# A change to a kernel

A Trainium2 kernel in Tile. Each change is traced through the code before it is run; then its result is given, and at the end why.

## The inputs

From the reference program:

~~~python
D_MODEL = 2048
BATCH = 1
SEQ = 512
DEPTH = 1
CTX_LEN = 256
GRID_W = 64
N_DIR = 2
MIX_WIDTH = D_MODEL
GLA_HEADS = 4
GLA_WIDTH = MIX_WIDTH // 2
GLA_DV = GLA_WIDTH // GLA_HEADS
GLA_DK = GLA_DV // 2
GLA_LR = 16
GLA_NORMALIZER = 16.0
MLSTM_HEADS = 4
MLSTM_WIDTH = MIX_WIDTH - GLA_WIDTH
MLSTM_DV = MLSTM_WIDTH // MLSTM_HEADS
MLSTM_DK = MLSTM_DV // 2
CHUNK = 64
D_FF = 128 * ((8 * D_MODEL // 3 + 127) // 128)
CONV_K = 3
EPS = 1e-6
PROJ_SIZES = (GLA_HEADS * GLA_DK, GLA_HEADS * GLA_DK, GLA_WIDTH, GLA_WIDTH, GLA_LR,
              MLSTM_HEADS * MLSTM_DK, MLSTM_HEADS * MLSTM_DK, MLSTM_WIDTH, MLSTM_WIDTH,
              N_DIR * 2 * MLSTM_HEADS)
PROJ_WIDTH = sum(PROJ_SIZES)
PROJ_SPLITS = tuple(int(s) for s in np.cumsum(PROJ_SIZES)[:-1])
kernel_name = 'hymba_gla_mlstm_convffn_prefix_block'
_drawn_inputs = setup_inputs
def setup_inputs(seed: int = 0) -> dict:
    key = jax.random.key(seed)
    ks = jax.random.split(key, 20)
    f32 = jnp.float32
    L = DEPTH
    def nrm(k, shape, s):
        return jax.random.normal(k, shape, f32) * s
    gate_base = jnp.array([0.0, 3.0], f32)[None, None, :, None]
    return {
        'x': nrm(ks[0], (BATCH, SEQ, D_MODEL), 1.0),
        'c': nrm(ks[1], (BATCH, D_MODEL), 1.0),
        'ctx': nrm(ks[2], (BATCH, CTX_LEN, D_MODEL), 1.0),
        'c_ctx': nrm(ks[3], (D_MODEL,), 1.0),
        'w_mod': nrm(ks[4], (L, D_MODEL, 6 * D_MODEL), D_MODEL ** -0.5),
        'b_mod': nrm(ks[5], (L, 6 * D_MODEL), 0.01),
        'g_norm1': 1.0 + nrm(ks[6], (L, D_MODEL), 0.05),
        'g_norm2': 1.0 + nrm(ks[7], (L, D_MODEL), 0.05),
        'w_in': nrm(ks[8], (L, D_MODEL, PROJ_WIDTH), D_MODEL ** -0.5),
        'gla_w_lr': nrm(ks[9], (L, N_DIR, GLA_LR, GLA_HEADS * GLA_DK), GLA_LR ** -0.5),
        'gla_b_lr': nrm(ks[10], (L, N_DIR, GLA_HEADS * GLA_DK), 0.1),
        'mlstm_b_gate': gate_base + nrm(ks[11], (L, N_DIR, 2, MLSTM_HEADS), 0.1),
        'gla_g_norm': 1.0 + nrm(ks[12], (L, GLA_DV), 0.05),
        'mlstm_g_norm': 1.0 + nrm(ks[13], (L, MLSTM_DV), 0.05),
        'w_out': nrm(ks[14], (L, MIX_WIDTH, D_MODEL), MIX_WIDTH ** -0.5),
        'w_up': nrm(ks[15], (L, D_MODEL, 2 * D_FF), D_MODEL ** -0.5),
        'conv_w': nrm(ks[16], (L, CONV_K, CONV_K, D_FF), 1.0 / CONV_K),
        'conv_b': nrm(ks[17], (L, D_FF), 0.01),
        'w_down': nrm(ks[18], (L, D_FF, D_MODEL), D_FF ** -0.5),
        'g_final': 1.0 + nrm(ks[19], (D_MODEL,), 0.05),
    }
def setup_inputs(seed=0):
    import zlib
    import numpy as np
    out = dict(_drawn_inputs(seed))
    spreads = {}
    factors = {'b_mod': 2.802,
     'gla_b_lr': 2.848,
     'gla_g_norm': 3.113,
     'mlstm_g_norm': 4.485,
     'conv_b': 21.515}
    for name, (base, spread) in spreads.items():
        noise = np.random.default_rng([zlib.crc32(name.encode()), seed]).standard_normal(out[name].shape)
        drawn = base * np.exp(spread * noise) if base else spread * noise
        out[name] = __import__('jax').numpy.asarray(drawn.astype(out[name].dtype))
    for name, factor in factors.items():
        out[name] = (out[name] * factor).astype(out[name].dtype)
    return out
~~~

## The kernel

This version passes the check below. Parts that the changes do not touch are left out, as marked.

~~~python
from contextlib import ExitStack
import numpy as np
import concourse.bacc as bacc
import concourse.bass as bass
import concourse.tile as tile
from concourse import mybir
from concourse._compat import with_exitstack
from concourse.bass_utils import run_bass_kernel_spmd
F32 = mybir.dt.float32
F32R = mybir.dt.float32r
BF16 = mybir.dt.bfloat16
U8 = mybir.dt.uint8
# ... lines 13 to 15 left out
P = 128
HW = 256
D = 2048
KT = D // P
KP = KT // 2
T = 512
TJ = T // P
TC = 256
CJ = TC // P
H = 4
DK = 128
DV = 256
# ... lines 28 to 31 left out
SCALE = DK ** -0.5
DECAY = 1.0 / 16.0
OFF = 192
HEAD = 256
EVEN = (0,)
# ... lines 37 to 42 left out
C_SA = C_SEG + T
C_ID = C_SA + 96
C_ONE = C_ID + P
C_LO = C_ONE + 1
C_END = C_LO + 2
# ... lines 48 to 74 left out
def block_kernel(ctx: ExitStack, tc: tile.TileContext, a: dict, out: bass.AP):
    nc = tc.nc
    V, S, G, PE = nc.vector, nc.scalar, nc.gpsimd, nc.tensor
    def pool(stack, name, bufs=1, space=None, waits="pool"):
        if space is None:
            return stack.enter_context(tc.tile_pool(name=name, bufs=bufs, reuse_waits=waits))
        return stack.enter_context(tc.tile_pool(name=name, bufs=bufs, space=space, reuse_waits=waits))
    def sub(o, x, y):
        V.tensor_tensor(out=o, in0=x, in1=y, op=ALU.subtract)
    def mul(o, x, y):
        return V.tensor_tensor(out=o, in0=x, in1=y, op=ALU.mult).ins
    def add(o, x, y):
        V.tensor_tensor(out=o, in0=x, in1=y, op=ALU.add)
    cast = [None]
    def split(hi, lo, x):
        cast[0] = S.copy(hi, x).ins
        return V.tensor_tensor(out=lo, in0=x, in1=hi.bitcast(F32), op=ALU.subtract).ins
    pinned = [False]
    def mm(*args, **kw):
        ins = PE.matmul(*args, **kw)
        if pinned[0]:
            tc.keep_in_program_order(ins)
    def tr(*args):
        ins = PE.transpose(*args)
        if pinned[0]:
            tc.keep_in_program_order(ins)
    def mm3(o, ah, al, bh, bl, start, stop, **kw):
        mm(o, ah, bh, start=start, stop=False, **kw)
        mm(o, ah, bl, start=False, stop=False, **kw)
        mm(o, al, bh, start=False, stop=stop, **kw)
    keep = pool(ctx, "keep")
    cst = keep.tile([P, C_END + 4], F32, name="cst")
# ... lines 107 to 109 left out
    eps, gate_shift = cst[:, C_END : C_END + 1], cst[:, C_END + 1 : C_END + 4]
    modc = {n: keep.tile([P, KT], F32, name=f"mod{n}") for n in (2, 3, 4, 5)}
    V.memset(eps, EPS)
    yp = pool(ctx, "yp")
    st_a = ExitStack()
    wraw = pool(st_a, "wraw", 4)
    mod_raw = []
    mods_done = set()
    mod_turn = [0]
    crow = [None]
    whi = pool(st_a, "whi", 2)
    wlo = pool(st_a, "wlo", 2)
    actp = pool(st_a, "actp")
    st_p = ExitStack()
    psA = pool(st_p, "psA", 6, PSUM)
# ... lines 125 to 130 stand in the diff
    ones = cst[:, C_ONE : C_ONE + 1].to_broadcast([P, P])
    gn1, gn2, gnf, gnh = cols[:, 0:16], cols[:, 16:32], cols[:, 128:144], cols[:, 144:148]
    bmod = cols[:, 32:128]
    def acc(name, shape=(P, T)):
        return (banks8[0] if banks8 else psA).tile(list(shape), F32, name=name, tag="acc")
    def psb(name, shape=(P, T)):
        return banks8[0].tile(list(shape), F32, name=name, tag="acc") if banks8 else \
            psB.tile(list(shape), F32, name=name, tag="psb")
    def ytile(k, name, shape=(P, T), dtype=F32):
        return yp.tile(list(shape), dtype, name=name, tag=f"y{k}")
    def acttile(k, part, name):
        return actp.tile([P, T], F32R, name=name, tag=f"a{part}{k}")
    last_rsqrt = [None, None]
    def mean_rsqrt(s, n, v, t, o):
        S.activation(t, s, AF.Ln, scale=1.0 / n, bias=eps[0 : s.shape[0], :])
        V.tensor_scalar(out=v, in0=s, scalar1=1.0 / n, scalar2=EPS, op0=ALU.mult, op1=ALU.add)
        last_rsqrt[0] = S.activation(o, t, AF.Exp, scale=-0.5).ins
        V.scalar_tensor_tensor(out=t, in0=o, scalar=-0.5, in1=o, op0=ALU.mult, op1=ALU.mult)
        mul(t, t, v)
        last_rsqrt[1] = V.scalar_tensor_tensor(out=o, in0=t, scalar=1.5, in1=o, op0=ALU.add, op1=ALU.mult).ins
# ... lines 151 to 159 left out
    def load_raw(src, name, n=2, w=512):
        raw = wts[0].tile([P, n, w], F32, name=f"raw_{name}", tag="raw")
        nc.sync.dma_start(raw, src)
        return raw
    def shifted_tile(pl, shape, dtype, by, pad=0, **kw):
        n = int(np.prod(shape[1:]))
        x = pl.tile([shape[0], n + max(by, pad) // 4], dtype, **kw)[:, by // 4 : by // 4 + n]
        return x.rearrange("p (a b) -> p a b", b=shape[2]) if len(shape) == 3 else x
    def split_new(x, name, shape, at=1, by=0):
        pad = HEAD if wts[at] is whi else 0
        hi = shifted_tile(wts[at], [P, *shape], F32R, by, pad, name=f"hi_{name}", tag=f"hi{at}")
        lo = shifted_tile(wts[at + 1], [P, *shape], F32R, by, pad, name=f"lo_{name}", tag=f"lo{at}")
        parted[0] = split(hi, lo, x)
        return hi, lo
    def load_split(src, name, n=2, w=512, queue=(), by=0, at=1):
        raw = load_raw(src, name, n, w)
        with tc.high_priority(), behind(queue):
            parts = split_new(raw, name, (n, w), at, by)
        fill()
        return parts
    def behind(queue):
        stack = ExitStack()
        for ins in queue:
            stack.enter_context(tc.issue_after(ins))
        return stack
    def load_sums(src, name, queue=()):
        x = load_raw(src, name).rearrange("p a (b c) -> p (a b) c", c=HW)
        s = wts[5].tile([P, 4, HW], F32, name=f"sum_{name}", tag="sum")
        with tc.high_priority(), behind(queue):
            plain = split_new(x[:, 0:3, :], f"a{name}", (3, HW), 3)
            add(s[:, 0:2, :], x[:, 0:3:2, :], x[:, 3:4, :].to_broadcast([P, 2, HW]))
            add(s[:, 2, :], s[:, 1, :], x[:, 0, :])
            add(s[:, 3, :], s[:, 2, :], x[:, 1, :])
            sums = split_new(s, f"b{name}", (4, HW))
        return plain, sums
    def unit_steps(src, name, xh, xl, accs, kps=range(KP), queue={}, by=0):
        n = len(accs)
        for kp in kps:
            wh, wl = load_split(src[kp], f"{name}_{kp}", w=P * n, queue=queue.get(kp, ()), by=0 if kp in EVEN else by)
            for i in range(n):
                for kk in range(2):
                    k = 2 * kp + kk
                    mm3(accs[i], wh[:, kk, P * i : P * i + P], wl[:, kk, P * i : P * i + P],
                        xh[k], xl[k], k == 2 * kps[0], k == 2 * kps[-1] + 1)
                yield 1.36
    def unit(src, name, xh, xl, n=4):
        accs = [acc(f"{name}_{i}") for i in range(n)]
        for _ in unit_steps(src, name, xh, xl, accs):
# ... lines 208 to 213 left out
            while debt > 0:
                took = next(steps, None)
                if took is None:
                    debt = 0.0
                    break
                debt -= took
    def mod_load(region, n):
        raws = []
        for q in range(4):
# ... lines 223 to 235 stand in the diff
        return bank, rows
    def mod_cols(region, n, bank, rows):
        pt = bank[:, 256:512].rearrange("p (b c) -> p b c", b=2)
        for b in range(2):
            tr(pt[:, b, :], rows[:, P * b : P * b + P], ident)
        ks = slice(2 * n, 2 * n + 2)
        o = (scol if region == 1 else shcol)[:, ks, :]
        with tc.high_priority():
            V.tensor_reduce(out=o, in_=pt.rearrange("p b (g c) -> p b c g", g=4)[:, :, 0:2, :], axis=mybir.AxisListType.X,
                            op=ALU.add)
            finish_cols(region, n)
    def finish_cols(region, n):
        ks = slice(2 * n, 2 * n + 2)
        o = (scol if region == 1 else shcol)[:, ks, :]
        if region == 1:
            for k in (2 * n, 2 * n + 1):
                V.tensor_scalar(out=scol[:, k, :], in0=scol[:, k, :], scalar1=bp1[:, k : k + 1],
                                scalar2=gn1[:, k : k + 1], op0=ALU.add, op1=ALU.mult)
        else:
            add(o, o, bmod[:, ks].unsqueeze(2).to_broadcast([P, 2, 2]))
    def mod_tile(name):
        if mod_raw:
            return mod_raw[-1].tile([P, 2, T], F32, name=name, tag="raw")
        mod_turn[0] ^= 1
        return wtile(name, ("sc", "qi")[mod_turn[0]], 2, T)
    def mod_chunk(region, k, i):
        name = f"m{region}_{k}_{i}"
        raw = mod_tile(f"raw_{name}")
        nc.sync.dma_start(raw, a["w_mod2"][i, region - 2, k])
        x = raw.rearrange("p a b -> p (a b)")
        at = 2 * (KT * (region - 2) + k) + i
        with tc.issue_after(parted[0]):
            V.scalar_tensor_tensor(out=x, in0=x, scalar=1.0, in1=crow[0], op0=ALU.mult, op1=ALU.mult,
                                   accum_out=mtot[:, at : at + 1])
    def mod_end(region):
        mods_done.add(region)
# ... lines 272 to 280 left out
        crow[0] = accp.tile([P, KP * P], F32, name=f"crow{i}", tag="sums")
        spread(crow[0], i)
    both_rows = [None]
    def last_rows(i):
        both_rows[0] = hcp.tile([P, 2, KP * P], F32, name=f"rows{i}", tag="hc67")
        for n in range(2):
            spread(both_rows[0][:, n, :], 2 * n + i)
    def last_load(i, r):
        raws = []
        for n in range(2):
            raws.append(mraw.tile([P, KP * P], F32, name=f"raw_n{i}{r}{n}", tag="raw"))
            nc.sync.dma_start(raws[n], a["w_mod0"][i, r, n])
        return raws
    def last_sums(i, r, raws, step):
        n, c = step // 2, step % 2
        at = 8 * r + 4 * n + 2 * c + i
        o = raws[n] if c else tmp.tile([P, KP * P], BF16, name=f"none{i}{r}{n}", tag="sq")
        V.scalar_tensor_tensor(out=o, in0=raws[n], scalar=1.0, in1=both_rows[0][:, c, :], op0=ALU.mult,
                               op1=ALU.mult, accum_out=mtot[:, at : at + 1])
    def last_end():
        ks = slice(KT - 2, KT)
        m = mtot[:, 0:16].rearrange("p (r n c i) -> p r n c i", r=2, n=2, c=2)
        for r, o in enumerate((shcol, scol)):
            add(o[:, ks, :], m[:, r, :, :, 0], m[:, r, :, :, 1])
        finish_cols(0, KP - 1)
        finish_cols(1, KP - 1)
    def mod_fillers(regions):
        fillers.append(lambda: mod_row(0))
        for i in range(2):
            for region in regions:
                fillers.extend(lambda r=region, k=k, i=i: mod_chunk(r, k, i) for k in range(KT))
                if i:
                    fillers.append(lambda r=region: mod_end(r))
            if i == 0:
                fillers.extend([lambda: mod_row(1)] + [lambda: None] * 4)
    def project_chunk(kp, wh, wl, o, g, first=0, last=KT - 1):
        ks = list(enumerate((2 * kp, 2 * kp + 1)))
# ... lines 318 to 324 stand in the diff
                for kk, k in ks:
                    mm3(o[:, b, :], hx[0][k][:, js], hx[1][k][:, js], wh[:, kk, 256:], wl[:, kk, 256:],
                        k == first and b == 0, k == last, skip_group_check=True)
# ... lines 328 to 334 stand in the diff
            rate[0] = 1.25 if h > H else 0
            wh, wl = load_split(a["w_heads"][h, kp], f"h{h}_{kp}", by=OFF)
            for g in range(6):
                project_chunk(kp, wh, wl, banks[g], g)
                yield (1.36, 1.36, 1.44, 1.44, 1.04, 1.04)[g]
    def early_group(kp, g, w, sums):
        ps = psb(f"a1_{kp}_{g}", BANKS[g])
        project_chunk(kp, *w, ps, g, 2 * kp, 2 * kp + 1)
        o = old = sums[g]
        if g < 4 and kp in (0, EARLY):
            pl, tag = (actp, f"ah{KT - 4 + g}") if kp == 0 else (yp, f"y{4 + g}")
            o = sums[g] = pl.tile(list(BANKS[g]), F32, name=f"e{kp}_{g}", tag=tag)
        scale = SCALE if g == 0 else 1.0
        with tc.high_priority():
            if kp == 0:
                S.activation(o, ps, AF.Copy, scale=scale)
            else:
                return V.scalar_tensor_tensor(out=o, in0=ps, scalar=scale, in1=old, op0=ALU.mult, op1=ALU.add).ins
    def early_pair(w, sums):
        (wh, wl), ps = w, [psb(f"a1_0_{g}", BANKS[g]) for g in range(2)]
        for n, (ws, xs) in enumerate(((wh, hx[0]), (wl, hx[0]), (wh, hx[1]))):
            for k in range(2):
                for g in range(2):
                    mm(ps[g], ws[:, k, P * g : P * g + P], xs[k], start=(n == 0 and k == 0), stop=(n == 2 and k == 1))
        for g in range(2):
            sums[g] = actp.tile(list(BANKS[g]), F32, name=f"e0_{g}", tag=f"ah{KT - 4 + g}")
            with tc.high_priority():
                S.activation(sums[g], ps[g], AF.Copy, scale=SCALE if g == 0 else 1.0)
    early_both = []
    def silu_rows():
        cr = [tmp.tile([2 * KT, P], F32, name=f"cr{i}", tag="rows") for i in range(2)]
        nc.sync.dma_start(cr[0], a["c_row"])
        S.activation(cr[1], cr[0], AF.Exp, scale=-1.0)
        V.tensor_scalar(out=cr[1], in0=cr[1], scalar1=1.0, scalar2=None, op0=ALU.add)
# ... lines 369 to 420 stand in the diff
            what = turns.get((kp, half))
            if what and g < 4:
                last_sums(*what, lasts[what], g)
            if what == (1, 0) and g == 4:
                last_end()
# ... lines 426 to 446 stand in the diff
                    ins = modulate(kp + 1, "xc")
# ... lines 448 to 467 stand in the diff
    glr = states.tile([98, T + TC], F32R, name="glr")
    acol = states.tile([P, 2, CJ + TJ, H], F32, name="acol")
    thr = states.tile([P, 2, TJ, H], F32, name="thr")
    gcol = states.tile([P, 2, TJ, H], F32, name="gcol")
    wc = states.tile([P, 2, CJ + 2 * TJ - 2, H], F32, name="wc")
    pick = states.tile([96, 128], F32R, name="pick")
    negg = [states.tile([36, T], F32R, name=f"neg{p}") for p in "hl"]
    bg = states.tile([36, 16], F32, name="bg")[:, 0:2]
# ... lines 476 to 481 stand in the diff
    hc = ([], [])
    late_hc = []
    EARLY = 4
    st_0 = ExitStack()
    xp = pool(st_0, "xp")
    tmp = pool(st_0, "tmp0", 2)
    mraw = pool(st_0, "mraw", 7)
    cact = xp.tile([P, KT, 32], F32, name="cact")
    cv = xp.tile([P, 32], F32, name="cv")
    ce = xp.tile([P, 32], F32, name="ce")
    bp1 = xp.tile([P, KT], F32, name="bp1")
# ... lines 493 to 506 stand in the diff
    V.reciprocal(out=ce, in_=ce)
    V.memset(cact, 0.0)
    mul(cact[:, :, 0], cv[:, 0:16], ce[:, 0:16])
    mul(cact[:, :, 1], cv[:, 16:32], ce[:, 16:32])
    V.tensor_scalar(out=bp1, in0=bmod[:, 16:32], scalar1=1.0, scalar2=None, op0=ALU.add)
    def stream_rstd(xs, o, name, n):
        tot = xp.tile([P, T], F32, name=f"sq_{name}", tag="sqs")
        for k, x in enumerate(xs):
            if k == 0:
                sq = tot
            elif len(xs) == KT:
                tag = f"ah{1 + k}" if k < 11 else f"al{k - 9}"
                sq = actp.tile([P, T], F32, name=f"sq_{name}{k}", tag=tag)
            else:
                sq = tmp.tile([P, T], F32, name=f"sq_{name}{k}", tag="sq")
            S.activation(sq, x, AF.Square)
            if k:
                add(tot, tot, sq)
        ps = psb(f"ss_{name}", (P, n))
        for i in range(0, T, n):
            mm(ps, ones, tot[:, i : i + n], start=(i == 0), stop=(i + n == T))
        var = tmp.tile([P, n], F32, name=f"var_{name}", tag="sq")
# ... lines 529 to 534 stand in the diff
            return V.scalar_tensor_tensor(out=lo, in0=x, scalar=shcol[:, k, c : c + 1], in1=hi.bitcast(F32), op0=ALU.add,
                                          op1=ALU.subtract).ins
        ks = (2 * n, 2 * n + 1)
        for k in ks:
            if "x" in streams:
                V.scalar_tensor_tensor(out=xl[k], in0=xl[k], scalar=scol[:, k, 0:1], in1=rl, op0=ALU.mult, op1=ALU.mult)
            if "c" in streams:
# ... lines 542 to 559 stand in the diff
        for k in (2 * n, 2 * n + 1):
            if not 4 <= k < 8:
                S.activation(xl[k], xl[k], AF.Identity, bias=shcol[:, k, 0:1])
    pinned[0] = True
    first, early_sums = project_first()
    pinned[0] = False
    wsm = xp.tile([P, KT, 32], F32, name="wsm", tag="sqs")
    nc.sync.dma_start(wsm, a["w_small"])
    early_w = early_both[0][0:98, :, DK + DV :]
    nc.sync.dma_start(early_w, a["w_lr"][0])
    nc.sync.dma_start(bg, a["b_gate"])
    mskf = mraw.tile([P, len(LEVELS), P], F32, name="mskf", tag="raw")
    nc.sync.dma_start(mskf, a["masks"])
    V.tensor_copy(msk, mskf)
    with tc.issue_after(parted[0]):
        V.tensor_copy(glr[96:98, :], cst[96:98, C_ONE : C_ONE + 1].to_broadcast([2, T + TC]))
    pickf = mraw.tile([96, 128], F32, name="pickf", tag="raw")
    nc.sync.dma_start(pickf, a["picks"])
    V.tensor_copy(pick, pickf)
    gm = [ytile(i, f"gm{i}", (P, n)) for i, n in enumerate((T, TC))]
    def small_rows(i):
        c0, n = ((0, T), (T, TC))[i]
        ps = psb(f"glr{c0}", (96, n))
        mm(ps, cc(C_SA, 96), gm[i], start=True, stop=True)
        o = glr[0:96, c0 : c0 + n]
        with tc.high_priority():
            S.copy(o, ps)
            V.scalar_tensor_tensor(out=o, in0=o.bitcast(F32), scalar=cc(C_LO, 1, 96), in1=ps, op0=ALU.mult, op1=ALU.add)
    def split_rows(wlr, raw):
        S.copy(wlr, raw)
        V.scalar_tensor_tensor(out=wlr, in0=wlr.bitcast(F32), scalar=cc(C_LO + 1, 1, 98), in1=raw,
                               op0=ALU.mult, op1=ALU.add)
    early_wlr = ytile(14, "wlr0", (P, 2, DK), F32R)[0:98]
    pinned[0] = True
    for c0, n, hs, m in ((0, T, hx, gm[0]), (T, TC, hc, gm[1])):
        ps = psb(f"gm{c0}", (P, n))
# ... lines 596 to 639 left out
        S.activation(t, t, AF.Exp, scale=-1.0)
        S.activation(t, t, AF.Ln, bias=1.0)
        V.scalar_tensor_tensor(out=o, in0=ps, scalar=0.0, in1=t, op0=ALU.min, op1=ALU.subtract)
# ... lines 643 to 658 left out
    def gla_prep(h, out):
        wlr = early_wlr
        if h:
            raw = wtile(f"wlraw{h}", "wlraw", 2, DK)[0:98]
# ... lines 663 to 666 left out
        t = wtile(f"lt{h}", "tmp", 2, T)
# ... lines 668 to 674 left out
        def scans():
# ... lines 676 to 682 left out
            for d in range(2):
                at = P * d + (P - 1) * (1 - d)
# ... lines 685 to 691 left out
        ps = psb(f"cdec{h}", (P, CJ, 2, DK))
# ... lines 693 to 697 left out
        ps = psb(f"csum{h}", (P, 2, CJ, DK))
# ... lines 699 to 711 left out
    def crossed(ex, b, fwd):
        n = T // (2 * b)
        at, step = (b, T - b) if fwd else (0, T + b)
# ... lines 715 to 730 left out
    def gla(h, pair, qk, v, kn, vn, yT, prep, fill, after, pending, first=iter(())):
# ... lines 732 to 737 left out
        ps = psb(f"sd{h}", (P, TJ))
        for j in range(TJ):
            mm(ps[:, j : j + 1], scd[:, j, :], cst[:, C_ONE : C_ONE + 1], start=True, stop=True)
        V.scalar_tensor_tensor(out=scd, in0=ident.unsqueeze(1).to_broadcast([P, TJ, P]), scalar=2.0,
                               in1=ps.unsqueeze(2).to_broadcast([P, TJ, P]), op0=ALU.mult, op1=ALU.mult)
# ... lines 743 to 745 left out
        for lv, b in enumerate(LEVELS):
# ... lines 747 to 756 left out
            for i in range(TJ):
                js = slice(P * i, P * i + P)
# ... lines 759 to 770 left out
            if lv == 1:
# ... lines 772 to 784 left out
                for d in range(2):
                    for i in range(TJ - 1):
                        S.activation(kt[d][:, i, :], bt[d][:, P * (i + d) : P * (i + d) + P], AF.Exp, scale=-DECAY,
                                     bias=ends[:, 0, d, i : i + 1])
# ... lines 789 to 813 left out
        junk = wtile(f"junk{h}", "kn", DV)
        ob = wtile(f"ob{h}", "tmp", TJ, DV)
        for j in (1, 2, 0, 3):
            po = psb(f"po{h}_{j}", (P, DV))
            js = slice(P * j, P * j + P)
# ... lines 819 to 826 left out
    def ml_gates(end):
        W = T + TC
        rows = [slice(32 * d, 32 * d + H) for d in range(2)]
# ... lines 830 to 897 left out
    def mlstm(h, _, qk, v, kn, vn, yT):
# ... lines 899 to 906 left out
        qs = wtile(f"qs{h}", "tmp", 2, T)
        pd = []
        for d in range(2):
            rows = slice(32 * d, 32 * d + H)
# ... lines 911 to 916 left out
            for i in range(TJ):
                js = slice(P * i, P * i + P)
# ... lines 919 to 927 left out
        ps = psb(f"ktt{h}", (P, TJ, P))
# ... lines 929 to 943 left out
        ps = psb(f"s{h}", (P, TJ, P))
        for i in range(TJ):
            js = slice(P * i, P * i + P)
# ... lines 947 to 958 left out
        junk = wtile(f"junk{h}", "kn", DV)
        ob = wtile(f"ob{h}", "la", TJ, DV)
        for j in range(TJ):
            for d in range(2):
                po = psb(f"po{h}_{j}{d}", (P, DV + 2))
                js = slice(P * j, P * j + P)
# ... lines 965 to 979 left out
        for _ in finish(h, ob, ssq, yT):
# ... lines 981 to 999 left out
        tiles = ([], (q, k), [v[:, b, :] for v in (v0, v1) for b in range(2)],
                 [e[:, 0:DK] for e in c], [e[:, DK:] for e in c])
# ... lines 1002 to 1016 left out
    tiles = evict(0, first)
# ... lines 1018 to 1026 left out
        for _ in steps:
# ... lines 1028 to 1036 left out
    mod_raw.append(pool(st_3, "mraw3", 4, waits="tile"))
# ... lines 1038 to 1054 left out
    def residual(k, ps, gate, sl=slice(0, T)):
# ... lines 1056 to 1059 left out
    def square(k, sums, pl, tag, sl=slice(0, T), apart=True):
        n = sl.stop - sl.start
        first = not sums
# ... lines 1063 to 1069 left out
        for _ in range(n):
            mm(o, ones, x, start=True, stop=True)
    def token_rstd(sums, pl, name, n=T, idle=0):
        nj = n // P
        ps = psb(f"ps_{name}", (P, nj))
# ... lines 1075 to 1090 left out
    bare, pre = (st_r.enter_context(tc.tile_pool(name=n, bufs=1, side="right")) for n in ("bare", "pre"))
    bh, bl, gate_w = [], [], {}
    for k in range(4):
        for part, name in ((bh, "h"), (bl, "l")):
            part.append(bare.tile([P, T], F32R, name=f"b{name}{k}", tag=f"{name}{k}"))
    bare.tile([P, 56], F32, name="bare_end")
    def gate_raw(kp):
        return load_raw(a["w_up3"][0][kp], f"ug0_{kp}", w=384)
    for kp in range(2, 7):
# ... lines 1100 to 1103 left out
    def bare_tile(k):
        sk = modc[4][:, k : k + 1]
        S.activation(bh[k], x2[k], AF.Copy, scale=sk)
        V.scalar_tensor_tensor(out=bl[k], in0=x2[k], scalar=sk, in1=bh[k].bitcast(F32), op0=ALU.mult, op1=ALU.subtract)
    def gate_product(i, kp, kk, xh, xl, start=False, stop=False):
        wh, wl = (w[:, kk, P * i : P * i + P] for w in gate_w[kp])
        mm3(gate_accs[i], wh, wl, xh, xl, start, stop, skip_group_check=True)
# ... lines 1111 to 1129 left out
    for kp in range(2):
        raw = gate_raw(kp)
        with tc.high_priority():
            gate_w[kp] = split_new(raw, f"ug0_{kp}", (2, 384))
        for kk in range(2):
# ... lines 1135 to 1138 left out
            else:
                V.scalar_tensor_tensor(out=shift_w, in0=raw[:, kk, :], scalar=bk, in1=shift_w, op0=ALU.mult, op1=ALU.add)
# ... lines 1141 to 1144 left out
    with tc.high_priority():
# ... lines 1146 to 1148 left out
    ps = psb("ps_shift", (P, 3))
    for i in range(3):
        mm(ps[:, i : i + 1], shift_w[:, P * i : P * i + P], cst[:, C_ONE : C_ONE + 1], start=(i == 0), stop=(i == 2),
           skip_group_check=True)
    S.copy(gate_shift, ps)
    with tc.high_priority():
        r2 = next(root)
        r2s = bare.tile([P, T], F32, name="r2s", tag="h0")
        S.copy(r2s, r2)
    for i in range(3):
        for kk in range(2):
            gate_product(i, 1, kk, bh[2 + kk], bl[2 + kk], stop=kk == 1)
# ... lines 1161 to 1165 left out
    wts[:] = [pool(ctx, n, b, waits="tile")
              for n, b in (("mraw", 4), ("mhi", 2), ("mlo", 2), ("ahi", 2), ("alo", 2), ("msum", 2))]
    even = pool(ctx, "even", waits="tile")
    ahead = {(p, j): even.tile([P, 4, HW], F32R, name=f"bq{p}{j}", tag=f"b{p}q{j}") for p in "hl" for j in EVEN}
    fp = pool(ctx, "fp", waits="tile")
    cwt = fp.tile([P, NF, 9], F32, name="cwt")
    cbt = fp.tile([P, 152], F32, name="cbt")[:, 0:NF]
    pads = fp.tile([P, 4, ROWS + 2, GW + 2], F32, name="pads")
    bp = {"q": pool(ctx, "bq", waits="tile")}
# ... lines 1175 to 1182 stand in the diff
    def kept(bi):
        tc.keep_in_program_order(bi)
    def weigh(k):
        return V.scalar_tensor_tensor(out=x2[k], in0=x2[k], scalar=modc[4][:, k : k + 1], in1=r2, op0=ALU.mult, op1=ALU.mult)
    def upper(k):
        return S.activation(h2[0][k], x2[k], AF.Identity, bias=modc[3][:, k : k + 1])
    def lower(k):
        return V.scalar_tensor_tensor(out=h2[1][k], in0=x2[k], scalar=modc[3][:, k : k + 1], in1=h2[0][k].bitcast(F32),
                                      op0=ALU.add, op1=ALU.subtract)
    def settle(i):
        return V.tensor_tensor(out=gate_accs[i], in0=gate_accs[i], in1=r2s, op=ALU.mult)
    with tc.high_priority():
# ... lines 1195 to 1200 left out
        for k in [*range(8, KT), *range(4)]:
            weigh(k)
            ins = upper(k).ins
            normed[k] = ins, lower(k).ins
    def half(k, i):
        return x2[k][:, HW * i : HW * i + HW]
    def rest(j):
        return half(4 * (j // 2) + 2, j % 2)
    def token_sums(j):
        k0, k1 = 2 * j, 2 * j + 1
        for k in (k0, k1):
            S.activation(x2[k], x2[k], AF.Identity, bias=modc[3][:, k : k + 1])
        sub(half(k0, 0), half(k0, 1), half(k0, 0))
        sub(half(k0, 1), half(k0, 1), half(k1, 1))
        sub(half(k1, 1), half(k1, 1), half(k0, 0))
        split(flat(bt[0][j][:, 0:2, :]), flat(bt[1][j][:, 0:2, :]), x2[k0])
        sub(rest(j), half(k1, 1), half(k1, 0))
        split(bt[0][j][:, 2, :], bt[1][j][:, 2, :], half(k1, 1))
# ... lines 1219 to 1226 left out
        ps = [acc(f"{name}_{n}", (P, 2, HW)) for n in range(7)]
        for kp in range(KP):
# ... lines 1229 to 1238 left out
    def four(ps, name, put, spare=()):
# ... lines 1240 to 1257 left out
    def up_gate(q):
        if q == 0:
# ... lines 1260 to 1266 left out
            with tc.high_priority():
                for i, ps in enumerate(gate_accs):
                    S.activation(pads[:, i, 1 : ROWS + 1, 1 : GW + 1], ps.rearrange("p (r c) -> p r c", c=GW), AF.Identity,
                                 bias=gate_shift[:, i : i + 1])
# ... lines 1271 to 1304 left out
        ps = seven(a["w_up4"][2 * q - 1], f"uv{q}", queue)
# ... lines 1306 to 1319 left out
    def down_block(q, blk, by_f=False):
# ... lines 1321 to 1323 left out
        ws = {}
        for pair in [fs[:odd]] * odd + [fs[p : p + 2] for p in range(odd, len(fs), 2)]:
            wh, wl = load_split(a["w_down"][blk][:, pair[0] : pair[0] + len(pair), :], f"d{pair[0]}_{blk}", n=len(pair),
                                at=1 if len(pair) == 2 else 3)
# ... lines 1328 to 1356 left out
    banks8.append(pool(ctx, "psM", 8, PSUM, waits="tile"))
# ... lines 1358 to 1361 left out
    for _ in unit_steps(a["w_up3"][1], "uv0", *h2, accs, [*range(2, KP), 0, 1], {2: normed[15], 3: normed[3]}, by=OFF):
        pass
    for i, ps in enumerate(accs):
# ... lines 1365 to 1390 left out
    class Late:
        at = {}
        def tile(self, shape, dtype, name, tag):
            n = self.at.setdefault(tag, len(self.at))
            return ytile((n + 8) % 16, name, shape, dtype)
# ... lines 1396 to 1410 left out
    for n, f in enumerate(fs):
        raw = wts[0].tile([P, T], F32, name=f"raw_dl{f}", tag="raw")
        wh, wl = (shifted_tile(bp["t"], (P, T), F32R, 512 - 2 * OFF, name=f"dl{part}{f}", tag=f"b{part}t{n}") for part in "hl")
# ... lines 1414 to 1458 left out
        for at, (n, i) in enumerate(order):
# ... lines 1460 to 1480 left out
        for _ in scaled(1, r3):
# ... lines 1482 to 1515 left out
    for row in range(0, 96, 32):
# ... lines 1517 to 1532 left out
def build(nc, arrays):
    ins = {k: nc.dram_tensor(f"in_{k}", v.shape, mybir.dt.from_np(v.dtype), kind="ExternalInput").ap()
# ... lines 1535 to 1544 left out
~~~

## The check

Each version is built for the chip and then run in the instruction-level simulator with its race detector on. The run must end, and the outputs must be finite and agree with the reference within bounds. A version can fail by a data race, a semaphore race, a deadlock, NaN or inf, wrong values, a read of memory that it has not written, or a refusal by the build. The simulator fills memory that was never written with NaN and refuses most reads of bytes that still belong to an earlier tile. Tile gives a tile its slot at its first write; tiles of one tag take their slots in the order in which the code first writes them, while other ready work may be reordered; a deadlock over slots is found when the kernel is built.

## Change 1, to the kernel above

~~~diff
--- before.py
+++ after.py
@@ -125,6 +125,8 @@
     psB = pool(st_p, "psB", 2, PSUM)
     wts = [wraw, whi, wlo]
     banks8 = []
+    def flat(x):
+        return x.rearrange("p a b -> p (a b)")
     def cc(off, n=P, p=P):
         return cst[0:p, off : off + n]
     ident = cc(C_ID)
@@ -223,13 +225,15 @@
             raws.append((wraw if q == 3 else mraw).tile([P, 4, 256], F32, name=f"raw_m{region}_{n}_{q}", tag="raw"))
             nc.sync.dma_start(raws[q], a["w_mod1"][region, n, q])
         return raws
-    def mod_rows(region, n, raws):
+    def mod_rows(region, n, raws, between=None):
         bank = psb(f"ps_m{region}_{n}")
         ps = bank[:, 0:256]
         for q in range(4):
             for g in range(4):
                 mm(ps[32 * g : 32 * g + 32, :], cact[:, 4 * q + g, :], raws[q][:, g, :],
                    start=(q == 0), stop=(q == 3), skip_group_check=True)
+            if between and q < 3:
+                between()
         rows = tmp.tile([P, 256], F32, name=f"rows_m{region}_{n}", tag="rows")
         with tc.high_priority():
             S.copy(rows, ps)
@@ -318,7 +322,7 @@
         if g < 2:
             c = slice(P * g, P * g + P)
             for kk, k in ks:
-                mm3(o, wh[:, kk, c], wl[:, kk, c], hx[0][k], hx[1][k], k == first, k == last)
+                mm3(o, wh[:, kk, c], wl[:, kk, c], hx[0][k], hx[1][k], k == first, k == last, skip_group_check=True)
         elif g < 4:
             for b in range(2):
                 js = slice(P * (2 * g - 4 + b), P * (2 * g - 3 + b))
@@ -328,7 +332,8 @@
         else:
             js = slice(P * (g - 4), P * (g - 3))
             for kk, k in ks:
-                mm3(o, hc[0][k][:, js], hc[1][k][:, js], wh[:, kk, P:], wl[:, kk, P:], k == first, k == last)
+                mm3(o, hc[0][k][:, js], hc[1][k][:, js], wh[:, kk, P:], wl[:, kk, P:], k == first, k == last,
+                    skip_group_check=True)
     BANKS = [(P, T)] * 2 + [(P, 2, DV)] * 2 + [(P, DK + DV)] * 2
     def project_steps(h, banks):
         for kp in range(KP):
@@ -369,52 +374,109 @@
         V.reciprocal(out=cr[1], in_=cr[1])
         mul(cr[1], cr[0], cr[1])
         nc.gpsimd.dma_start(crow_d, cr[1])
+    def idle(n):
+        ps = psb("idle")
+        for _ in range(n):
+            mm(ps, flat(cact[:, 0:4, :]), flat(cact), start=True, stop=True)
+    def bare(n, streams):
+        for k in (2 * n, 2 * n + 1):
+            for x, c, o in ((xl[k], 0, hx), (xc[k], 1, hc)):
+                if "xc"[c] in streams:
+                    token_tiles(k, c)
+                    sk = scol[:, k, c : c + 1]
+                    S.activation(o[0][k], x, AF.Copy, scale=sk)
+                    V.scalar_tensor_tensor(out=o[1][k], in0=x, scalar=sk, in1=o[0][k].bitcast(F32), op0=ALU.mult,
+                                           op1=ALU.subtract)
+    def columns(js):
+        for j in js:
+            junk = tmp.tile([P, P], F32, name=f"diag{j}", tag="rows")
+            V.scalar_tensor_tensor(out=junk, in0=rstd[:, P * j : P * j + P], scalar=1.0, in1=ident, op0=ALU.mult,
+                                   op1=ALU.mult, accum_out=rcol[:, j : j + 1])
+    def scale_first(banks, sums, stream):
+        if stream == "x":
+            for o in (*sums[0:2], *banks[0:2]):
+                mul(o, o, rl)
+        for o in (sums, banks):
+            for j in range(TJ) if stream == "x" else range(TJ, TJ + CJ):
+                part = o[2 + j // 2][:, j % 2, :] if stream == "x" else o[j]
+                S.activation(part, part, AF.Copy, scale=rcol[:, j : j + 1])
+    first_bias = {}
+    def first_shifts(ws):
+        V.tensor_copy(cact[:, 0:2, 0:2], shcol[:, 0:2, :])
+        ps = psb("ps_first", (P, 256))
+        for k in range(2):
+            for g in range(4):
+                mm(ps[32 * g : 32 * g + 32, :], cact[:, k, :], ws[1 - g // 2][:, k, 256 * (g % 2) : 256 * (g % 2) + 256],
+                   start=(k == 0), stop=(k == 1), skip_group_check=True)
+        rows = tmp.tile([P, 256], F32, name="rows_first", tag="rows")
+        with tc.high_priority():
+            S.copy(rows, ps)
+        nc.gpsimd.dma_start(brow_d, rows)
+        for h in (0, 1):
+            o = first_bias[h] = mraw.tile([P, KP * P], F32, name=f"bias{h}", tag="raw")
+            def row(half, c, at, n, dims):
+                base = (32 * (2 * (1 - h) + half) + c) * 256
+                nc.gpsimd.dma_start(o[:, at : at + n], bass.AP(brow_d.tensor, brow_d.offset + base + (P if n == P else 0), dims))
+            row(0, 0, 640, 2, [[1, P], [P, 2]])
+            row(1, 0, 384, 256, [[0, P], [1, 256]])
+            row(0, 1, 0, P, [[0, P], [1, P]])
+            row(1, 1, P, 256, [[0, P], [1, 256]])
+    def shift_first(banks, sums):
+        o = first_bias[1][:, 640:641]
+        V.tensor_scalar(out=o, in0=o, scalar1=SCALE, scalar2=None, op0=ALU.mult)
+        for h, xs in ((0, banks), (1, sums)):
+            b = first_bias[h]
+            for i in range(2):
+                S.activation(xs[i], xs[i], AF.Identity, bias=b[:, 640 + i : 641 + i])
+            for i in range(2):
+                add(xs[2 + i], xs[2 + i], b[:, 384:640].unsqueeze(1).to_broadcast([P, 2, DV]))
+            for i in range(2):
+                add(xs[4 + i], xs[4 + i], b[:, 0:384])
     def project_first():
         banks = [acc(f"a0_{g}", BANKS[g]) for g in range(6)]
         both = accp.tile([P, CJ, T], F32, name="e0_c", tag="sums")
         early_both.append(both)
         sums = [None] * 4 + [both[:, j, 0 : DK + DV] for j in range(CJ)]
-        for k in range(14):
-            mm(banks[5], xl[k][:, 0:P], xl[k][:, 0 : DK + DV], start=True, stop=True)
+        w1 = load_split(a["w_heads"][1, 0], "h1_0", by=OFF)
+        load_tokens(range(2))
+        nc.sync.dma_start(xcp[0], a["ctxT"][0])
+        w0 = load_split(a["w_heads"][0, 0], "h0_0", by=OFF)
+        load_tokens(range(2, KT))
+        raws = {r: mod_load(r, 1) for r in (1, 0)}
+        idle(4)
+        rows = mod_rows(1, 0, first_mod, lambda: idle(1))
+        idle(1)
+        mod_cols(1, 0, *rows)
+        with tc.high_priority():
+            bare(0, "x")
+            bare(0, "c")
+        idle(3)
+        early_pair(w1, sums)
+        for g in range(2, 6):
+            early_group(0, g, w1, sums)
+        for g in range(2):
+            project_chunk(0, *w0, banks[g], g, 0, 1)
+        w1 = load_split(a["w_heads"][1, 1], "h1_1", by=OFF)
+        for j in range(1, KT // 2):
+            nc.sync.dma_start(xcp[j], a["ctxT"][j])
+        w0_raw = load_raw(a["w_heads"][0, 1], "h0_1")
         stream_rstd(xl, rl, "l", T)
-        for r in (1, 0):
-            mod_cols(r, 0, *mod_rows(r, 0, mod_load(r, 0)))
-        w1, w0 = (load_split(a["w_heads"][h, 0], f"h{h}_0", by=OFF) for h in (1, 0))
-        for j in range(KT // 2):
-            nc.sync.dma_start(xcp[j], a["ctxT"][j])
-        raws = {r: mod_load(r, 1) for r in (1, 0)}
-        with tc.high_priority():
-            ins = modulate(0, "x")
-        for _ in range(6):
-            mm(banks[5][:, 0:P], ones, rl[:, 0:P], start=True, stop=True)
-        early_pair(w1, sums)
-        for g in range(2, 4):
-            early_group(0, g, w1, sums)
-        project_chunk(0, *w0, banks[0], 0)
+        for g in range(2, 5):
+            project_chunk(0, *w0, banks[g], g, 0, 1)
         rows = mod_rows(1, 1, raws[1])
-        project_chunk(0, *w0, banks[1], 1)
+        project_chunk(0, *w0, banks[5], 5, 0, 1)
         mod_cols(1, 1, *rows)
-        with tc.high_priority(), tc.issue_after(ins):
-            stream_rstd([x.rearrange("p a b -> p (a b)") for x in xcp], rc, "c", TC)
-            ins = modulate(0, "c")
-        for g in range(2, 4):
-            project_chunk(0, *w0, banks[g], g)
         rows = mod_rows(0, 1, raws[0])
-        early_group(0, 4, w1, sums)
+        idle(1)
         mod_cols(0, 1, *rows)
-        early_group(0, 5, w1, sums)
-        with tc.issue_after(ins):
-            modulate(1, "xc")
-        w1 = load_split(a["w_heads"][1, 1], f"h1_1", by=OFF)
+        with tc.high_priority():
+            modulate(1, "x")
+            columns(range(TJ))
+            scale_first(banks, sums, "x")
         for r in (1, 0):
             raws[r] = mod_load(r, 2)
-        nc.sync.dma_start(cst[:, 0:C_ID], a["consts"][:, 0:C_ID])
-        project_chunk(0, *w0, banks[4], 4)
-        rows = mod_rows(1, 2, raws[1])
-        project_chunk(0, *w0, banks[5], 5)
-        mod_cols(1, 2, *rows)
-        shifted(0)
-        loads = {(1, 1): (0, 1), (2, 0): (0, 0), (3, 0): (1, 1), (3, 1): (1, 0)}
+        idle(3)
+        loads = {(2, 0): (0, 1), (2, 1): (0, 0), (3, 0): (1, 1), (3, 1): (1, 0)}
         turns = {(2, 1): (0, 1), (3, 0): (0, 0), (4, 0): (1, 1), (4, 1): (1, 0)}
         lasts = {}
         def last_step(kp, half, g):
@@ -426,21 +488,39 @@
         for kp in range(1, KP):
             if kp == 1:
                 silu_rows()
-                last_rows(0)
             for g in range(6):
-                if g == 5 and kp + 1 < KP - 1:
+                if g == 5 and 1 < kp < KP - 2:
                     rows = mod_rows(0, kp + 1, raws[0])
+                if kp == 1 and g == 2:
+                    with tc.high_priority():
+                        stream_rstd([x.rearrange("p a b -> p (a b)") for x in xcp], rc, "c", TC)
+                        modulate(1, "c")
+                        columns(range(TJ, TJ + CJ))
+                        scale_first(banks, sums, "c")
+                if kp == 2 and g == 2:
+                    rows = mod_rows(1, 3, raws[1])
                 ins = early_group(kp, g, w1, sums)
                 with tc.issue_after(ins):
                     last_step(kp, 0, g)
+                if kp == 2 and g == 2:
+                    mod_cols(1, 3, *rows)
                 if g == 2:
                     with tc.issue_after(ins):
-                        w0 = load_split(a["w_heads"][0, kp], f"h0_{kp}", by=OFF)
-                    if kp + 2 < KP - 1:
-                        raws[1] = mod_load(1, kp + 2)
+                        if kp == 1:
+                            with tc.high_priority():
+                                w0 = split_new(w0_raw, "h0_1", (2, 512), by=OFF)
+                        else:
+                            w0 = load_split(a["w_heads"][0, kp], f"h0_{kp}", by=OFF)
+                    if kp == 2:
+                        raws[0] = mod_load(0, 3)
                     if (kp, 0) in loads:
                         lasts[loads[kp, 0]] = last_load(*loads[kp, 0])
-            if kp + 1 < KP:
+                    if 1 < kp < KP - 3:
+                        raws[1] = mod_load(1, kp + 2)
+                    if kp == KP - 3:
+                        raws[2] = mod_load(0, 0)
+                        first_w = {h: load_raw(a["w_heads"][h, 0], f"b{h}") for h in (1, 0)}
+            if kp > 1 and kp + 1 < KP:
                 if kp + 1 < KP - 1:
                     mod_cols(0, kp + 1, *rows)
                 with tc.issue_after(ins):
@@ -448,20 +528,45 @@
             if kp == 3:
                 last_rows(1)
             shifted(kp)
+            if kp == KP - 1:
+                with tc.high_priority():
+                    shift_first(banks, sums)
             for g in range(6):
-                if g == 3 and kp + 2 < KP - 1:
+                if g == 3 and 1 < kp < KP - 3:
                     rows = mod_rows(1, kp + 2, raws[1])
+                if kp == 1 and g in (2, 4):
+                    r = 2 - g // 2
+                    rows = mod_rows(r, 2, raws[r])
+                if kp == KP - 3 and g == 1:
+                    rows = mod_rows(0, 0, raws[2])
                 project_chunk(kp, *w0, banks[g], g)
                 with tc.issue_after(ins):
                     last_step(kp, 1, g)
+                if kp == 1 and g in (2, 4):
+                    mod_cols(2 - g // 2, 2, *rows)
                 if g == 2 and kp + 1 < KP:
                     w1 = load_split(a["w_heads"][1, kp + 1], f"h1_{kp + 1}", by=OFF)
-                    if kp + 2 < KP - 1:
+                    if kp == 1:
+                        raws[1] = mod_load(1, 3)
+                        with tc.issue_after(ins):
+                            last_rows(0)
+                        nc.sync.dma_start(cst[:, 0:C_ID], a["consts"][:, 0:C_ID])
+                    elif kp + 2 < KP - 1:
                         raws[0] = mod_load(0, kp + 2)
                     if (kp, 1) in loads:
                         lasts[loads[kp, 1]] = last_load(*loads[kp, 1])
-                if g == 3 and kp + 2 < KP - 1:
+                if g == 3 and 1 < kp < KP - 3:
                     mod_cols(1, kp + 2, *rows)
+                if kp == KP - 3 and g == 2:
+                    mod_cols(0, 0, *rows)
+                    with tc.issue_after(ins):
+                        modulate(0, "xc")
+                    shifted(0)
+                if kp == KP - 3 and g == 5:
+                    first_shifts(first_w)
+            if kp == 1:
+                with tc.high_priority():
+                    ins = modulate(2, "xc")
         return banks, sums
     st_h = ExitStack()
     states = pool(st_h, "states")
@@ -476,6 +581,7 @@
     accp = pool(st_h, "accp")
     dram = ctx.enter_context(tc.tile_pool(name="dram", bufs=1, space=bass.MemoryType.DRAM))
     crow_d = dram.tile([2 * KT, P], F32, name="crow_d", tag="crow")
+    brow_d = dram.tile([P, 256], F32, name="brow_d", tag="brow")
     st_hc = ExitStack()
     hcp = pool(st_hc, "hcp")
     hx = ([], [])
@@ -493,14 +599,17 @@
     scol = xp.tile([P, KT, 2], F32, name="scol")
     shcol = xp.tile([P, KT, 2], F32, name="shcol")
     rstd = xp.tile([P, T + TC], F32, name="rstd")
+    rcol = xp.tile([P, TJ + CJ], F32, name="rcol")
     nc.sync.dma_start(cv, a["cvec"])
     xl = [ytile(k, f"xl{k}") for k in range(KT)]
     xcp = [actp.tile([P, 2, TC], F32, name=f"xc{j}", tag=f"al{KT // 2 + j}") for j in range(KT // 2)]
     xc = [xcp[k // 2][:, k % 2, :] for k in range(KT)]
-    for k in range(KT):
-        nc.sync.dma_start(xl[k], a["xT"][k])
     nc.sync.dma_start(cst[:, C_ID : C_LO + 2], a["consts"][:, C_ID : C_LO + 2])
     nc.sync.dma_start(cols, a["cols"])
+    first_mod = mod_load(1, 0)
+    def load_tokens(ks):
+        for k in ks:
+            nc.sync.dma_start(xl[k], a["xT"][k])
     S.preload_act_table_set("natural_log_exp_and_others")
     S.activation(ce, cv, AF.Exp, scale=-1.0)
     V.tensor_scalar(out=ce, in0=ce, scalar1=1.0, scalar2=None, op0=ALU.add)
@@ -529,6 +638,20 @@
         scr = tmp.tile([P, n], F32, name=f"scr_{name}", tag="sq")
         mean_rsqrt(ps, D, var, scr, o)
     rl, rc = rstd[:, 0:T], rstd[:, T:]
+    def token_tiles(k, c):
+        if len((hx, hc)[c][0]) > k:
+            return
+        if c == 0:
+            hx[0].append(acttile(k, "h", f"hTh{k}"))
+            hx[1].append(acttile(k, "l", f"hTl{k}"))
+        elif k < 12:
+            hc[0].append(hcp.tile([P, TC], F32R, name=f"hch{k}"))
+            hc[1].append(hcp.tile([P, TC], F32R, name=f"hcl{k}"))
+        else:
+            if k == 12:
+                late_hc.append(hcp.tile([P, 8, TC], F32R, name="hc67", tag="hc67"))
+            for i in range(2):
+                hc[i].append(late_hc[0][:, 2 * (k - 12) + i, :])
     def modulate(n, streams):
         def part(x, r, k, c, hi, lo):
             S.activation(hi, x, AF.Identity, bias=shcol[:, k, c : c + 1])
@@ -542,18 +665,10 @@
                 V.scalar_tensor_tensor(out=xc[k], in0=xc[k], scalar=scol[:, k, 1:2], in1=rc, op0=ALU.mult, op1=ALU.mult)
         for k in ks:
             if "x" in streams:
-                hx[0].append(acttile(k, "h", f"hTh{k}"))
-                hx[1].append(acttile(k, "l", f"hTl{k}"))
+                token_tiles(k, 0)
                 ins = part(xl[k], rl, k, 0, hx[0][k], hx[1][k])
             if "c" in streams:
-                if k < 12:
-                    hc[0].append(hcp.tile([P, TC], F32R, name=f"hch{k}"))
-                    hc[1].append(hcp.tile([P, TC], F32R, name=f"hcl{k}"))
-                else:
-                    if k == 12:
-                        late_hc.append(hcp.tile([P, 8, TC], F32R, name="hc67", tag="hc67"))
-                    for i in range(2):
-                        hc[i].append(late_hc[0][:, 2 * (k - 12) + i, :])
+                token_tiles(k, 1)
                 ins = part(xc[k], rc, k, 1, hc[0][k], hc[1][k])
         return ins
     def shifted(n):
@@ -1175,8 +1290,6 @@
     def operand(j, part, what, name, shape, dtype=F32R):
         pl = even if what == "q" and j in EVEN else bp[what]
         return pl.tile(list(shape), dtype, name=name, tag=f"b{part}{what}{j}")
-    def flat(x):
-        return x.rearrange("p a b -> p (a b)")
     bq = [[ahead.get((part, j)) or operand(j, part, "q", f"bq{part}{j}", (P, 4, HW)) for j in range(KP)] for part in "hl"]
     h2 = [[flat(b[k // 2][:, 2 * (k % 2) : 2 * (k % 2) + 2, :]) for k in range(KT)] for b in bq]
     normed = {}
~~~

### Trace

1. The hunks in diff order.
 - `flat` moves up to stand beside `cc`; the old definition goes in the last hunk.
 - `mod_rows` gains `between`, called after q 0..2, between matmuls into one `psb` bank.
 - `project_chunk` gains `skip_group_check=True` for g<2 and g>=4.
 - New helpers are `idle`, `bare`, `columns`, `scale_first`, `first_shifts` and `shift_first`. They use tags "rows" and "raw", the tile `rcol` and the DRAM tile `brow_d`.
 - `project_first` is reordered: pair 0 is projected from unnormalised tokens, scaled later and shifted at kp 7.
 - The loop moves mod loads, and `modulate(0, "xc")` goes to kp == KP-3 = 5.
 - `brow_d`, `rcol`, `first_mod` and `load_tokens` are set up; the token DMAs are split.
 - `token_tiles` takes the creation of hx/hc tiles out of `modulate`.

2. Moves of names. `flat` is first used by `idle` and later by `h2`, and both stand after the new definition. `bare` is a function here, and later `bare, pre = (...)` rebinds the name in the same scope. The function is called only inside `project_first()`, which finishes before that rebinding. Closed.

3. `idle`: `flat(cact[:, 0:4, :])` is [128, 128] and `flat(cact)` is [128, 512]; the output is [128, 512] fp32, one bank. `cact` is memset and two columns are filled before `project_first`. Each call takes its own `psb` tile out of two; in `mod_rows` the bank of the mod rows stays live while `idle` uses the other. Two live banks fit, and successive idle tiles follow in order on TensorE. Closed.

4. `first_mod` and the pools. `mod_load(1, 0)` takes 3 of the 7 `mraw` slots and 1 of the 4 `wraw` slots. `raws` for (1,1) and (0,1) need 6 more mraw slots, 9 in all, so the second tile of (0,1) waits for a slot of `first_mod`. Its readers, the matmuls of `mod_rows(1, 0, first_mod, ...)`, need only DMAs queued earlier and `cact`. In `wraw` the order is first_mod, h1_0, h0_0, m(1,1), then m(0,1) waiting for a slot of one of these. No cycle is made there.

5. Middle trip, kp = 2, in `mraw`: (0,3) takes 3, `last_load(0,1)` takes 2, `mod_load(1,4)` takes 3, which makes 8 against 7. The last one waits for (0,3), read at g == 5 of the same half; no load queued behind it on the SP queue is needed sooner. Closed.

6. The mod columns. `modulate(2)` at the end of kp 1 needs (1,2) and (0,2): g in (2, 4) gives r = 1, then 0. `modulate(3)` needs (1,3), done at kp 2 g 2, and (0,3), done after g 5. At kp 2, 3, 4 regions (1,4), (1,5), (1,6) follow, and (0,4), (0,5), (0,6) at kp 3, 4, 5. All are written before use. (0,0) comes last: `rows = mod_rows(0, 0, raws[2])` at kp 5, g 1, then `mod_cols(0, 0, *rows)` at g 2.

7. `first_shifts`: group g writes partitions 32g..32g+31 from `ws[1 - g // 2]`, so head 1 is in groups 0 and 1. `base = (32 * (2 * (1 - h) + half) + c) * 256` gives group 0 for h=1 and 2 for h=0. That agrees, with row c being the stream. Columns 0:384 and 384:642 of the bias tile are written before `shift_first` reads them. The indices close.

8. Tags of `actp`, which has one buffer per tag. `stream_rstd` puts squares in ah2..ah11 and al2..al6; `bare(0, ...)` takes ah0, ah1, al0, al1; the early sums take ah12..ah15. These are disjoint in time. The remaining tenants are the context tokens: `xcp = [actp.tile([P, 2, TC], F32, name=f"xc{j}", tag=f"al{KT // 2 + j}") ...]`, so xcp[0] holds tag al8 and contains xc[0] and xc[1].

9. Question: who is the next tenant of al8, and is xcp[0] finished by then? `acttile(k, "l", ...)` uses tag `a{part}{k}`, so `hTl8` has tag al8. It is first written in `modulate(4, "xc")`, which covers k = 8, 9. The loop runs `ins = modulate(kp + 1, "xc")` under `if kp > 1 and kp + 1 < KP`, so `modulate(4)` stands at the end of the first half of kp = 3.

10. Last use of xcp[0]. In the removed code `modulate(0, "c")` ran before the loop, so xc[0] and xc[1] were consumed there. In the new code `bare(0, "c")` only reads them, and the real use is `modulate(0, "xc")` at kp == 5, g == 2 of the second half. That call executes `V.scalar_tensor_tensor(out=xc[k], in0=xc[k], scalar=scol[:, k, 1:2], in1=rc, ...)` for k = 0, 1, then `part(xc[k], rc, k, 1, ...)`. Both touch xcp[0], so its slot is released only after kp 5.

11. Can the kp 5 use run ahead of the kp 3 write? `part` needs `shcol` of pair 0, region 0, which comes from `mod_cols(0, 0, *rows)`. Its matmuls are traced in kp 5 while `pinned[0] = True`, so `tc.keep_in_program_order(ins)` places them behind every earlier matmul. Among those are the kp 4 matmuls, `early_group(4, g, ...)` for g < 2, which read `hx[1][8]`, that is `hTl8`. The `issue_after(ins)` around the call adds an edge on top.

12. The ring is therefore: `hTl8` waits for the slot al8; al8 waits for `modulate(0, "xc")`; that waits for the pinned matmuls of kp 5; those follow the kp 4 matmuls; those need `hTl8`. Could another slot serve? `actp = pool(st_a, "actp")` has bufs=1, so tag al8 has one slot. Could `hTl8` come first? xcp[0] is written by the DMA `nc.sync.dma_start(xcp[0], a["ctxT"][0])` long before. Nothing breaks the ring.

13. Other tags after the finding. xcp[1] (al9) is consumed by `modulate(1, "c")` at kp 1, and xcp[2] (al10) by `modulate(2, "xc")` at the end of kp 1, both ahead of their successors. xl[4..7] share y4..y7 with the early sums of kp 4 and are consumed by kp 2. xl[0], xl[1] keep y0, y1 past kp 5, and the next tenant printed on y0, `gm0`, comes after `project_first`. Only al8 is affected.

14. Weighing: the waits, tags and bias indices elsewhere close. The al8 ring depends on no timing, and slot cycles are found when the kernel is built, ahead of any simulated value. The expected first failure is a deadlock over the slot of tag al8 between xcp[0] and `hTl8`.

Verdict before the run: it deadlocks (chance of passing: 6 in 100).

### Result

The version deadlocked.

~~~text
DeadlockException: Deadlock detected!
Tile crow0_4540 (needed by I-4541, InstDMACopy from kernel.py::283) is waiting for a slot of tag 'sums' of pool 'accp' (bufs=1); all of that tag's slots are held by e0_c_176.
Tile hTl8_1182 (needed by I-1184, InstTensorScalarPtr from kernel.py::658) is waiting for a slot of tag 'al8' of pool 'actp' (bufs=1); all of that tag's slots are held by xc0_144.
Tile raw_m1_6_0_1334 (needed by I-1335, InstDMACopy from kernel.py::226) is waiting for a slot of tag 'raw' of pool 'mraw' (bufs=7); all of that tag's slots are held by raw_m0_5_0_1230, raw_m0_5_1_1232, raw_m0_5_2_1234, raw_n100_1238, raw_n101_1240, raw_n110_1111, raw_n111_1113.
Tile raw_m0_6_3_1460 (needed by I-1461, InstDMACopy from kernel.py::226) is waiting for a slot of tag 'raw' of pool 'wraw' (bufs=4); all of that tag's slots are held by raw_h0_4_1328, raw_h1_5_1448, raw_m0_5_3_1236, raw_m1_6_3_1340.
Tile hi_h1_5_1450 (needed by I-1452, InstTensorCopy from kernel.py::90) is waiting for a slot of tag 'hi1' of pool 'whi' (bufs=2); all of that tag's slots are held by hi_h0_4_1330, hi_h1_4_1226.
Tile wlr0_2030 (needed by I-2062, InstTensorCopy from kernel.py::704) is waiting for a slot of tag 'y14' of pool 'yp' (bufs=1); all of that tag's slots are held by xl14_142.
If the tiles on a line above must be live at the same time, raise bufs= for their tag or give some of them another tag.
  line 1655, in kernel: build(nc, arrays)
  line 1650, in build: with tile.TileContext(nc) as tc:
~~~

## Trying a fix

Steps 9 to 12 found it: the message's `hTl8_1182` waits for 'al8' (bufs=1), held by `xc0_144`. A repair by the tags alone must give `xcp[0]` a slot whose successor comes after kp 5. Only al14 and al15 qualify among these eight; rotating the tags needs no memory.

~~~diff
--- before.py
+++ after.py
@@ -603,5 +603,5 @@
     nc.sync.dma_start(cv, a["cvec"])
     xl = [ytile(k, f"xl{k}") for k in range(KT)]
-    xcp = [actp.tile([P, 2, TC], F32, name=f"xc{j}", tag=f"al{KT // 2 + j}") for j in range(KT // 2)]
+    xcp = [actp.tile([P, 2, TC], F32, name=f"xc{j}", tag=f"al{(14, 8, 9, 10, 11, 12, 13, 15)[j]}") for j in range(KT // 2)]
     xc = [xcp[k // 2][:, k % 2, :] for k in range(KT)]
     nc.sync.dma_start(cst[:, C_ID : C_LO + 2], a["consts"][:, C_ID : C_LO + 2])
~~~

`xcp[0]` on al14 is finished at kp 5, before `modulate(7)` writes `hTl14` at kp 6. `xcp[1]` to `xcp[5]` finish in an earlier `modulate` than their successors. `xcp[6]` now shares al13 with `hTl13` inside `modulate(6)`, as `xcp[7]` and `hTl15` already do on al15; its reads do not depend on `hTl13`. The space is unchanged. What remains is a fault at kp 5 to 7 that the deadlock hid, such as wrong bias values. Chance of passing: 80 in 100.

The patched version passed the check.

The pass confirms that the rotated tags cure the ring. No `issue_after` edge is added and no part of the change is given up; only the waits over slots change: `hTl14` now waits for `xcp[0]`, and `hTl13` for `xcp[6]` inside one `modulate`. Putting `xcp[0]` on al15 and `xcp[7]` on al14 would be another repair, not tried. The try's "must" asks too much: the first matmuls that read `hTl12` and `hTl13` come at kp 6, behind those that `modulate(0, "xc")` waits for, so this ring does not rule out al12 and al13, which were not tried either. The patched version was not run on a chip.

## Why change 1 failed

A tag with one slot passes to its next tile only after the last use of the tile that holds it, so that use may not depend on the next tile's first write, nor on anything that follows from it, such as a reader of that tile. The rule comes from the code and the build's message. Before the change `modulate(0, "c")` stood ahead of the loop, and the first pair of context tokens was finished long before its successor.

On a chip. The build stops while the instructions are being ordered, so no program exists and nothing reaches a chip.

The trace in hindsight. The forecast was right, and for the cause reported. Steps 9 to 12 decided it. The tags in step 8 hold: k = 1 to 10 gives ah2 to ah11, and k = 11 to 15 gives al2 to al6. Its words "disjoint in time" are false: the three groups are disjoint by tag, while the early sums in ah12..ah15 stay live as the squares are written. That changes nothing in the verdict. Step 13's "Only al8 is affected" agrees with the repair: the other tags are rotated only to make room for `xcp[0]`. The result bears out step 12; the patched version bears out, in the simulator, the order of the mod columns in step 6 and the bias indices in step 7.

To carry over. When a change moves the last use of a tile later and that tile's tag has one slot, take that tag, find the next tile written under it, and check that the moved use does not depend on that next tile's first write or on a reader of it, whether through data or, as here, through matmuls kept in program order.
